# A change to a kernel

A Trainium2 kernel in raw Bass. Each change is traced through the code before it is run; then its result is given, and at the end why.

## The inputs

From the reference program:

~~~python
D_MODEL = 1024
BATCH = 1
SEQ = 256
DEPTH = 2
POOL_WINDOWS = (2, 4, 8, 16)
N_POOL_GROUPS = len(POOL_WINDOWS)
POOL_WIDTH = D_MODEL // 2
POOL_GROUP = POOL_WIDTH // N_POOL_GROUPS
POOL_OUT_GROUP = D_MODEL // N_POOL_GROUPS
ATTN_HEADS = 8
HEAD_DIM = 64
ATTN_WIDTH = ATTN_HEADS * HEAD_DIM
MOBA_BLOCK = 256
MOBA_TOPK = 3
Q_CHUNK = 16
N_BRANCHES = 2
IN_WIDTH = POOL_WIDTH + 3 * ATTN_WIDTH + N_BRANCHES * D_MODEL
PEER_HEADS = 8
PEER_NKEYS = 128
PEER_EXPERTS = PEER_NKEYS * PEER_NKEYS
PEER_QDIM = 256
PEER_HALF = PEER_QDIM // 2
PEER_TOPK = 16
TOKEN_CHUNK = 128
EPS = 1e-6
kernel_name = "hybrid_pool_moba_peer_trunk"
_drawn_inputs = setup_inputs
def setup_inputs(seed: int = 0) -> dict:
    key = jax.random.key(seed)
    ks = jax.random.split(key, 14)
    f = jnp.float32
    nrm = lambda k_, shape, s: jax.random.normal(k_, shape, f) * s
    return {
        "x": nrm(ks[0], (BATCH, SEQ, D_MODEL), 1.0),
        "mix_norm": 1.0 + nrm(ks[1], (DEPTH, D_MODEL), 0.02),
        "w_in": nrm(ks[2], (DEPTH, D_MODEL, IN_WIDTH), D_MODEL ** -0.5),
        "w_pool": nrm(ks[3], (DEPTH, N_POOL_GROUPS, POOL_GROUP, POOL_OUT_GROUP), POOL_GROUP ** -0.5),
        "pool_scale": 1.0 + nrm(ks[4], (DEPTH, D_MODEL), 0.02),
        "w_attn_up": nrm(ks[5], (DEPTH, ATTN_WIDTH, D_MODEL), ATTN_WIDTH ** -0.5),
        "w_out": nrm(ks[6], (DEPTH, D_MODEL, D_MODEL), D_MODEL ** -0.5),
        "ffn_norm": 1.0 + nrm(ks[7], (DEPTH, D_MODEL), 0.02),
        "peer_wq": nrm(ks[8], (DEPTH, D_MODEL, PEER_HEADS * PEER_QDIM), D_MODEL ** -0.5),
        "peer_keys": nrm(ks[9], (DEPTH, 2, PEER_NKEYS, PEER_HALF), PEER_HALF ** -0.5),
        "peer_u": nrm(ks[10], (DEPTH, PEER_EXPERTS, D_MODEL), D_MODEL ** -0.5),
        "peer_v": nrm(ks[11], (DEPTH, PEER_EXPERTS, D_MODEL), PEER_HEADS ** -0.5),
        "final_norm": 1.0 + nrm(ks[12], (D_MODEL,), 0.02),
    }
def setup_inputs(seed=0):
    import zlib
    import numpy as np
    out = dict(_drawn_inputs(seed))
    spreads = {}
    factors = {}
    for name, (base, spread) in spreads.items():
        noise = np.random.default_rng([zlib.crc32(name.encode()), seed]).standard_normal(out[name].shape)
        drawn = base * np.exp(spread * noise) if base else spread * noise
        out[name] = __import__('jax').numpy.asarray(drawn.astype(out[name].dtype))
    for name, factor in factors.items():
        out[name] = (out[name] * factor).astype(out[name].dtype)
    return out
~~~

## The kernel

This version passes the check below. Parts that the changes do not touch are left out, as marked.

~~~python
from contextlib import ExitStack
from math import ceil
import numpy as np
import concourse.bass as bass
from concourse import mybir
F32 = mybir.dt.float32
U32 = mybir.dt.uint32
ALU = mybir.AluOpType
ACT = mybir.ActivationFunctionType
AX = mybir.AxisListType
P = 128
S = 256
NT = S // P
D = 1024
KC = D // P
HEADS, DH = 8, 64
# ... lines 17 to 19 left out
AW = HEADS * DH
NA = AW // P
PH, NK, TOPK = 8, 128, 16
# ... lines 23 to 31 left out
CHUNK_TICKS = (5, 6, 7, 8, 9, 10, 12, 13, 14, 15, 17, 18, 20, 21, 23, 24, 25, 26, 31, 32.5, 34, 35.5,
               42, 45, 48, 51, 54, 57, 60, 63)
EASY = range(29, 46)
CW = 256
CHUNK = KC * CW
UPW = 512
C_Q, C_K, C_V, C_P, C_GATE = 0, 2, 4, 6, 8
C_UP = C_GATE + 8
C_OUT = C_UP + 2
C_PQ = C_OUT + 4
CHUNKS = C_PQ + 8
W_SLOTS = 2
HELD = 12
# ... lines 45 to 50 stand in the diff
TICKS = HK // 2
DIAGS = 3
COLS = 16
NEVER = 1 << 30
DMA_SCRATCH = 2048
OUTS = 4
# ... lines 57 to 73 stand in the diff
        c[:, C_SHORT + g * REACH:C_SHORT + (g + 1) * REACH] = w / np.minimum(np.arange(REACH) + 1, w)
    return c
def weight_chunks(w_in, w_attn_up, w_out, peer_wq):
    depth = w_in.shape[0]
    def cut(w, width):
# ... lines 79 to 81 left out
    return np.concatenate([cut(w_in, CW), cut(w_attn_up, UPW), cut(w_out, CW), cut(peer_wq, CW)], axis=1)
def sides(mix_norm, ffn_norm, peer_keys):
    depth = mix_norm.shape[0]
    gains = np.stack([mix_norm, ffn_norm], axis=1).reshape(depth, 2 * KC, P).transpose(0, 2, 1)
    return np.concatenate([peer_keys.transpose(0, 3, 1, 2).reshape(depth, P, KEYS), gains], axis=2)
def gain_rows(ffn_norm, pool_scale, final_norm):
    depth = ffn_norm.shape[0]
    rows = np.stack([ffn_norm, pool_scale, np.broadcast_to(final_norm, ffn_norm.shape)], axis=1)
    return rows.reshape(depth, G_ROWS, P)
def build(nc, consts, chunks, uv, x, side, rows, w_pool, pool_scale, out):
    depth = side.shape[0]
    windows = depth * NT
    with ExitStack() as ctx:
        def sb(name, shape, dt=F32):
            return ctx.enter_context(nc.sbuf_tensor(name, shape, dt))
        def sem(name):
            return ctx.enter_context(nc.semaphore(name))
        cst = sb("cst", [P, C_END])
        ident = cst[:, C_ID:C_ID + P]
        iota16 = cst[:, C_IOTA:C_IOTA + TOPK]
        xs = sb("xs", [P, NT * D])
        tok = sb("tok", [P, D])
        hT = sb("hT", [P, KC, P])
# ... lines 105 to 111 stand in the diff
        carry = sb("carry", [P, NG * REACH])
        carried = carry[:, :].rearrange("p (g n) -> p g n", n=REACH)
        v_sb = sb("v_sb", [P, NT * AW])
        kT = sb("kT", [P, NA, P])
        mix = sb("mix", [P, NG * (REACH + P)])
# ... lines 117 to 119 left out
        stat = sb("stat", [P, 2, 3])
# ... lines 121 to 136 left out
        buf1 = sb("buf1", [P, 2 * D])
        gates = buf1[:, :]
        pqT = score = buf1[:, :].rearrange("p (a n) -> p a n", a=NHP)
        buf2 = sb("buf2", [P, HEADS * S])
        soft = softT = buf2[:, :].rearrange("p (h n) -> p h n", h=HEADS)
        later_kT = soft[:, HEAD_PAIRS[-1][0]:HEAD_PAIRS[-1][1] + 1:2, :]
        tmp = junk = buf2[:, 0:D]
        rinv_all = buf2[:, 0:P]
# ... lines 145 to 150 stand in the diff
        arg = sb("arg", [P, 2])
        th = sb("th", [P, 2])
        wgt = sb("wgt", [P, COLS])
        diag = sb("diag", [P, DIAGS, P])
        gelu_bias = sb("gelu_bias", [P, 1])
        banks = [ctx.enter_context(nc.psum_tensor(f"bank{i}", [P, BANK], F32)) for i in range(6)]
        ybank = [ctx.enter_context(nc.psum_tensor(f"ybank{i}", [P, BANK], F32)) for i in range(2)]
        row_landed = [sem(f"row_landed{i}") for i in range(RING)]
# ... lines 159 to 164 stand in the diff
        side_in = sem("side_in")
        gains_in = sem("gains_in")
        scale_in = sem("scale_in")
        wpool_in = sem("wpool_in")
        out_in = sem("out_in")
        w_used = sem("w_used")
        bank_full = sem("bank_full")
        a_done, v_done = sem("a_done"), sem("v_done")
        ssq_done = sem("ssq_done")
        rinv_done = sem("rinv_done")
        root_done = sem("root_done")
        rinv_copied = sem("rinv_copied")
# ... lines 177 to 181 left out
        merged_done = sem("merged_done")
# ... lines 183 to 190 left out
        dot_done = sem("dot_done")
# ... lines 192 to 194 left out
        dve_summed = sem("dve_summed")
        pe_summed = sem("pe_summed")
        x_final = sem("x_final")
# ... lines 198 to 203 stand in the diff
            return buf2[:, t * D:(t + 1) * D]
        def blocks(b):
# ... lines 206 to 216 stand in the diff
            return query_tick(w, h) + (2 if w else 1.5)
        def head_tick(w, h, step):
# ... lines 219 to 225 stand in the diff
                return ()
            return (1,) if t in shared else (0, 1)
        def rows_on_vector(t):
# ... lines 229 to 239 left out
        def streamed(mixes, stream_row):
            running = [[mix, -NEVER] for mix in mixes]
            advance(running, -1)
            for t in range(windows * TICKS):
                for r in range(2):
# ... lines 245 to 254 stand in the diff
        def read(w, name):
            done = reads[job[w, name]]
            return done, sum(d is done for d in reads[:job[w, name] + 1])
        def claimed(pe, w, name, reader):
            n = len(reads)
            job[w, name] = n
            reads.append(reader)
            if n >= len(banks):
                done = reads[n - len(banks)]
                pe.wait_ge(done, sum(d is done for d in reads[:n - len(banks) + 1]))
            return banks[n % len(banks)]
        def everywhere(pe, w, row, name):
            for n in range(2):
# ... lines 268 to 272 left out
                ins.then_inc(bank_full, 1)
        def tensor_mix(pe, w):
            tile, layer = w % NT, w // NT
            sources = tile + 1
            def claim(name, reader):
                return claimed(pe, w, name, reader)
# ... lines 279 to 311 stand in the diff
                for m in range(2):
                    if m:
                        yield due(c + 1)
                    wt = weights(c + m)
                    for k in range(KC):
                        ins = pe.matmul(b[:, m * CW:(m + 1) * CW], hT[:, k, :], wt[k][:, :],
                                        start=(k == 0), stop=(k == KC - 1))
                    if m == 0:
                        through(c, ins)
                freed[w, c + 1] = filled(name, ins)
            def cols_by(c, name, n, reader=a_done):
                yield due(c)
                b = claim(name, reader)
                for m in range(n):
                    if m:
                        through(c + m - 1, ins)
                        yield due(c + m)
                    wt = weights(c + m)
                    for half in range(2):
                        lo = half * P
                        for k in range(KC):
                            if c == C_Q and m == half == 0 and k % 4 == 0:
                                pe.wait_ge(*read(w, f"h{k // 4}"))
# ... lines 335 to 340 stand in the diff
                    for k in ks:
                        if r == 0 and k in (4, 6):
                            pe.wait_ge(*read(w, f"g{k // 2 - 1}"))
                        ins = pe.matmul(b[:, 0:P], wt[k][:, r * P:(r + 1) * P], hT[:, k, :],
                                        start=(k == 0), stop=(k == KC - 1))
                    return ins
                def scores(r, b):
                    pe.wait_ge(*read(w, f"pq0{'ab'[r]}"))
                    filled(f"score0{'ab'[r]}", pe.matmul(b[:, 0:NK], pqT[:, r, :], keysT[:, r, :],
                                                         start=True, stop=True))
                filled("pq0a", side(0, claim("pq0a", a_done), range(KC)))
                a_scores, b = claim("score0a", a_done), claim("pq0b", a_done)
                side(1, b, range(4))
# ... lines 354 to 360 stand in the diff
                pe.wait_ge(x_in[w], 16)
            else:
# ... lines 363 to 376 stand in the diff
                    o, c = (hd % 2) * DH, hd // 2
                    for s in range(sources):
                        its = later_kT[o:o + DH, c // 2, (c % 2) * P:(c % 2 + 1) * P] if s else kT[o:o + DH, c, :]
                        ins = pe.matmul(b[:, m * S + s * P:m * S + (s + 1) * P], qT[o:o + DH, c, :], its,
# ... lines 381 to 385 left out
            if tile == 0 and layer:
                pe.wait_ge(gains_in, 16 * (layer + 1))
# ... lines 388 to 399 left out
            pe.wait_ge(*read(w, "p"))
            pe.wait_ge(wpool_scaled, layer + 1)
            for n in range(2):
                b = claim(f"pool{n}", v_done)
                for j in range(4):
                    g, lo = 2 * n + j // 2, (j % 2) * P
# ... lines 406 to 410 left out
            pe.wait_ge(*read(w, "soft3"))
# ... lines 412 to 420 left out
            for n in range(2):
                yield due(C_UP + n)
                if n == 0:
                    pe.wait_ge(*read(w, "o"))
                wt, b = weights(C_UP + n, UPW), claim(f"up{n}", v_done)
# ... lines 426 to 430 left out
            for n in range(OUTS):
# ... lines 432 to 434 left out
                wt, b = weights(C_OUT + n), claim(f"out{n}", x_mixed)
                for k in range(KC):
                    if n == 0 and k % 4 == 0:
                        pe.wait_ge(merged_done, 2 * w + k // 4 + 1)
# ... lines 439 to 448 left out
            pe.wait_ge(*read(w, "g0"))
            if tile == 0:
                pe.wait_ge(side_in, 16 * (layer + 1))
            if w == 0:
                first_query()
            else:
# ... lines 455 to 461 stand in the diff
                pe.wait_ge(*read(w, f"pq{h}"))
                b = claim(f"score{h}", a_done)
                for r in range(2):
# ... lines 465 to 470 stand in the diff
            everywhere(pe, windows, G_FINAL, "final")
        def tensor_row(pe, t, r):
            w, n = t // TICKS, t % TICKS
            if n == r == 0:
                pe.wait_ge(x_final, 2 * w)
            last = w == windows - 1
            if last and n == TICKS // 2 and r == 0:
                pe.wait_ge(x_mixed, OUTS * windows)
# ... lines 479 to 491 left out
        def scalar_mix(act, w):
            tile, layer = w % NT, w // NT
            width = (tile + 1) * P
            def copy_out(name, dst, view=blocks, func=ACT.Copy, scale=1.0):
                act.activation(dst, view(filled_bank(act, w, name)), func, scale=scale).then_inc(a_done, 1)
            def flat(b):
                return b[:, :]
            def first(n):
                return lambda b: b[:, 0:n * P].rearrange("p (k n) -> p k n", n=P)
# ... lines 501 to 513 stand in the diff
                    act.wait_ge(expert_ready, experts_of(w - 1, 2 * c + 1))
                copy_out(f"gate{c}", gates[:, c * BANK:(c + 1) * BANK], flat, ACT.Tanh, 0.5)
            def exps(n):
                for hd in HEAD_PAIRS[n]:
                    act.wait_ge(smax_done, HEADS * w + HEAD_ORDER.index(hd) + 1)
                    act.activation(soft[:, hd, 0:width], soft[:, hd, 0:width], ACT.Exp, bias=smax[:, hd:hd + 1],
                                   accum_out=ssum[:, hd:hd + 1]).then_inc(exp_done, 1)
            def normalise(lo):
                act.wait_ge(srec_done, w + 1)
                for hd in range(lo, lo + 2):
                    act.activation(soft[:, hd, 0:width], soft[:, hd, 0:width], ACT.Copy,
                                   scale=srec[:, hd:hd + 1]).then_inc(soft_done, 1)
            def soft_out(n):
                copy_out(f"soft{n}", softT[:, 2 * n:2 * n + 2, 0:width],
# ... lines 528 to 550 stand in the diff
            exps(1)
            yield when(w, 15)
            if tile:
                act.wait_ge(carry_made, layer + 1)
                act.activation(reached[:, :, 0:REACH], carried, ACT.Copy)
# ... lines 556 to 558 left out
            act.activation(reached[:, :, REACH:], blocks(filled_bank(act, w, "p")), ACT.Copy).then_inc(p_copied, 1)
# ... lines 560 to 585 left out
            copy_out("o", oT[:, :, :])
            yield when(w, 26)
            gate(3)
            yield when(w, 30)
# ... lines 590 to 596 stand in the diff
            turned(1)
            yield when(w, 40.5)
            turned(2)
            yield when(w, 41)
# ... lines 601 to 607 stand in the diff
                copy_out("pq0a", pqT[:, 0:1, :], first(1))
                root(1)
                copy_out("score0a", score[:, 0:1, :], first(1), scale=stat[:, 1, 2:3])
                copy_out("pq0b", pqT[:, 1:2, :], first(1))
                copy_out("score0b", score[:, 1:2, :], first(1), scale=stat[:, 1, 2:3])
            else:
                root(1)
            for h in range(0 if w else 1, PH):
                yield score_tick(w, h) - (0 if w else 0.5)
                copy_out(f"pq{h}", pqT[:, 2 * h:2 * h + 2, :], first(2))
                yield score_tick(w, h) + (1 if w else 0.5)
# ... lines 619 to 624 stand in the diff
                           accum_out=gsum[:, 0:1]).then_inc(top_exp, 1)
        def scalar_tops(act, w):
            for h in range(0 if w else 1, PH):
# ... lines 628 to 633 left out
        def scalar_row(act, t, r):
            w, n = t // TICKS, t % TICKS
            c = (2 * t + r) % COLS
            if n % (TOPK // 2) == r == 0:
                act.wait_ge(prob_ready, PH * w + n // (TOPK // 2) + 1)
            act.wait_ge(dot_done, 2 * t + r + 1)
# ... lines 640 to 657 left out
            act.activation(diag[:, nth % DIAGS, :], ident, ACT.Copy, scale=wgt[:, c:c + 1]).then_inc(diag_done, 1)
        steps = [0]
        def step(ins):
            ins.then_inc(dve_step, 1)
            steps[0] += 1
# ... lines 663 to 669 stand in the diff
            dve.reciprocal(mean, mean).then_inc(rinv_done, 1)
        def vector_mix(dve, w):
            tile, layer = w % NT, w // NT
            width = (tile + 1) * P
            def bank(name):
                return filled_bank(dve, w, name)
# ... lines 676 to 700 left out
            def maximum():
                dve.tensor_scalar(cmax[:, :], cv[:, 0:1], -1.0, None, ALU.mult).then_inc(cmax_done, 1)
            def sum_search(h, eight):
                cand = score[:, 2 * h:2 * h + 2, :].rearrange("p a k -> p (a k)")
                if eight == 0:
                    all_sums(cand.rearrange("p (i j) -> p i j", i=TOPK), TOPK)
                    if PH * w + h:
                        dve.wait_ge(top_exp, PH * w + h)
# ... lines 709 to 723 left out
            def experts(h, lo, n):
# ... lines 725 to 728 left out
                dve.tensor_scalar(expert[:, h * TOPK + lo:h * TOPK + lo + n], picked[:, 0, these],
                                  float(layer * EXPERTS), None, ALU.add).then_inc(expert_ready, 1)
            def one_hot(h):
                return score[:, 2 * h:2 * h + 2, :].rearrange("p a (k i) -> p (a k) i", i=TOPK)
            def first_experts():
                for r in range(2):
                    dve.wait_ge(*read(w, f"score0{'ab'[r]}"))
# ... lines 736 to 744 left out
            def weigh_heads(h):
                mine = prob[:, h * TOPK:(h + 1) * TOPK]
                dve.wait_ge(top_exp, PH * w + h + 1)
# ... lines 748 to 771 stand in the diff
                b = bank(f"qk{n}")
                for m, hd in enumerate(heads):
                    slope = 2.0 ** (-8.0 * (hd + 1) / HEADS)
                    ins = dve.scalar_tensor_tensor(
                        out=soft[:, hd, 0:width], in0=cst[:, C_SHORT - width:C_SHORT],
                        scalar=slope, in1=b[:, m * S:m * S + width], op0=ALU.mult, op1=ALU.add)
                ins.then_inc(v_done, 1)
                dve.wait_ge(*read(w, f"qk{n}"))
# ... lines 780 to 795 left out
            if tile == 0:
                for g, wide in enumerate(WINDOWS):
                    lo = REACH - wide + 1
# ... lines 799 to 802 left out
            for g, wide in enumerate(WINDOWS):
                lo = REACH - wide + 1
                ins = dve.scalar_tensor_tensor(out=mT[:, g, :], in0=reached[:, g, lo:lo + P], scalar=1.0 / wide,
                                               in1=b[:, g * P:(g + 1) * P], op0=ALU.mult, op1=ALU.subtract)
            ins.then_inc(v_done, 1)
            if tile == 0:
                yield when(w, 18)
                dve.wait_ge(wpool_in, 16 * (layer + 1))
# ... lines 811 to 831 left out
            for n in range(2):
# ... lines 833 to 836 left out
                dve.scalar_tensor_tensor(out=tmp[:, cols], in0=gates[:, D + n * BANK:D + (n + 1) * BANK], scalar=1.0,
                                         in1=bank(f"up{n}")[:, :], op0=ALU.add, op1=ALU.mult).then_inc(v_done, 1)
                settle(dve)
                dve.wait_ge(*read(w, f"up{n}"))
                dve.tensor_tensor(merged[:, cols], merged[:, cols], tmp[:, cols], ALU.add).then_inc(merged_done, 1)
            for n in range(OUTS):
                yield when(w, 33 + 1.5 * n)
                part = x_of(tile)[:, n * CW:(n + 1) * CW]
                dve.scalar_tensor_tensor(out=part, in0=bank(f"out{n}")[:, 0:CW], scalar=0.5, in1=part,
                                         op0=ALU.mult, op1=ALU.add).then_inc(x_mixed, 1)
            yield when(w, 42)
            if w == 0:
                dve.wait_ge(x_mixed, OUTS)
                dve.scalar_tensor_tensor(out=tmp, in0=x_of(tile), scalar=1.0, in1=x_of(tile), op0=ALU.mult,
                                         op1=ALU.mult, accum_out=stat[:, 1, 0:1]).then_inc(ssq_done, 1)
# ... lines 852 to 864 left out
            for h in range(0 if w else 1, PH):
                yield head_tick(w, h, 0) - 0.5
                dve.wait_ge(*read(w, f"score{h}"))
# ... lines 868 to 877 left out
                pick_side(1, 0, TOPK, one_hot(h))
                experts(h, 0, TOPK)
                weigh_heads(h)
# ... lines 881 to 888 stand in the diff
                                         in1=filled_bank(dve, w, f"gain{n}")[:, :], op0=ALU.mult,
                                         op1=ALU.mult).then_inc(v_done, 1)
            dve.wait_ge(*read(w, "gain1"))
        def dot(dve, g):
            at = g % COLS
            dve.wait_ge(row_landed[g % RING], 16 * (g // RING + 1))
            dve.scalar_tensor_tensor(out=ring[:, g % RING, 0:D], in0=ring[:, g % RING, 0:D], scalar=1.0,
                                     in1=tok[:, :], op0=ALU.mult, op1=ALU.mult,
                                     accum_out=dots[:, at:at + 1]).then_inc(dot_done, 1)
        def weighted(dve, t, r):
# ... lines 899 to 905 left out
            dve.scalar_tensor_tensor(out=total, in0=ring[:, (2 * t + r) % RING, D:2 * D], scalar=wgt[:, c:c + 1],
                                     in1=total, op0=ALU.mult, op1=ALU.add).then_inc(dve_summed, 1)
        def close(dve, w):
            dve.wait_ge(dve_summed, vector_rows(TICKS * (w + 1)))
            dve.wait_ge(pe_summed, tensor_rows(TICKS * (w + 1)))
            for m in range(2):
                part = x_of(w % NT)[:, m * BANK:(m + 1) * BANK]
                dve.tensor_tensor(part, part, ybank[m][:, :], ALU.add).then_inc(x_final, 1)
        def close_last(dve):
            t = windows * TICKS - 1
            dve.wait_ge(pe_summed, tensor_rows(t))
            for r in range(2):
# ... lines 918 to 921 left out
                for m in range(2):
                    part = x_of((windows - 1) % NT)[:, m * BANK:(m + 1) * BANK]
                    ins = dve.scalar_tensor_tensor(
# ... lines 925 to 927 left out
                    if r:
                        ins.then_inc(x_final, 1)
# ... lines 930 to 941 left out
        def final_scalar(act, tile):
# ... lines 943 to 953 left out
            act.activation(normed(tile)[:, 0:BANK], normed(tile)[:, 0:BANK], ACT.Copy,
                           scale=stat[:, tile, 2:3]).then_inc(normed_a, 1)
        def final_vector(dve, tile):
# ... lines 957 to 964 left out
            dve.wait_ge(root_done, 2 * windows + tile + 1)
            dve.wait_ge(gained, 2 * tile + 2)
            dve.tensor_scalar(normed(tile)[:, BANK:D], normed(tile)[:, BANK:D], stat[:, tile, 2:3], None,
                              ALU.mult).then_inc(normed_v, 1)
# ... lines 969 to 971 left out
        with nc.Block(no_gpsimd_drain=True) as block:
# ... lines 973 to 977 left out
            def _(act):
                act.dma_start(cst[:, 0:C_DIST], consts[:, 0:C_DIST]).then_inc(ident_in, 16)
                act.dma_start(beside[:, :], side[0]).then_inc(side_in, 16)
                act.dma_start(gains[:, :], rows[0]).then_inc(gains_in, 16)
# ... lines 982 to 997 left out
            def _(pool):
                for g in range(windows * HK):
                    w, at = g // HK, g % HK
                    if g == 0:
                        pool.wait_ge(expert_ready, 1)
                    elif g == 8:
# ... lines 1004 to 1009 stand in the diff
                            pool.wait_ge(pe_summed, tensor_rows(t) + rows_on_tensor(t).index(r) + 1)
                        else:
                            pool.wait_ge(dve_summed, vector_rows(t) + rows_on_vector(t).index(r) + 1)
# ... lines 1013 to 1015 left out
                    ).then_inc(row_landed[g % RING], 16)
            @block.sync
            def _(sp):
                def chunk(w, c):
                    if c in HELD_CHUNKS:
                        if w % NT:
                            return
                        if w:
# ... lines 1024 to 1038 stand in the diff
                    sp.wait_ge(bank_full, job[NT * layer - 1, f"score{PH - 1}"] + 1)
# ... lines 1040 to 1065 stand in the diff
                        sp.wait_ge(done, t + 1)
                        sp.dma_start(out[0, t * P:(t + 1) * P, cols], normed(t)[:, cols]).then_inc(out_in, 16)
                sp.wait_ge(out_in, 16 * 2 * NT)
def kernel(**inputs):
    import concourse.bacc as bacc
# ... lines 1071 to 1084 stand in the diff
    for name, v in laid.items():
        v = np.ascontiguousarray(v)
        arrays[f"in_{name}"] = v
# ... lines 1088 to 1092 left out
~~~

## The check

Each version is built for the chip and then run in the instruction-level simulator with its race detector on. The run must end, and the outputs must be finite and agree with the reference within bounds. A version can fail by a data race, a semaphore race, a deadlock, NaN or inf, wrong values, a read of memory that it has not written, or a refusal by the build. The simulator fills memory that was never written with NaN and refuses most reads of bytes that still belong to an earlier tile.

## Change 1, to the kernel above

~~~diff
--- before.py
+++ after.py
@@ -45,6 +45,7 @@
 HELD_CHUNKS = range(C_UP, C_UP + HELD)
 SLOT_CHUNKS = [c for c in range(CHUNKS) if c not in HELD_CHUNKS]
 EARLY = C_UP
+NEXT_CHUNKS = (C_K, C_K + 1, C_V, C_V + 1)
 HEAD_PAIRS = [(hd, hd + 2) for hd in range(HEADS) if hd % 4 < 2]
 HEAD_ORDER = [hd for heads in HEAD_PAIRS for hd in heads]
 RING = 7
@@ -57,17 +58,19 @@
 REACH = max(WINDOWS)
 C_ID = 0
 C_IOTA = C_ID + P
-C_DIST = C_IOTA + TOPK
+C_GAIN = C_IOTA + TOPK
+C_DIST = C_GAIN + 2 * KC
 C_SHORT = C_DIST + S
 C_END = C_SHORT + NG * REACH
 G_FFN, G_POOL, G_FINAL = 0, KC, 2 * KC
 G_ROWS = 3 * KC
 KEYS = 2 * NK
 SIDE = KEYS + 2 * KC
-def constants():
+def constants(gains):
     c = np.zeros((P, C_END), np.float32)
+    c[:, C_GAIN:C_DIST] = gains
     c[:, C_ID:C_ID + P] = np.eye(P, dtype=np.float32)
-    c[:, C_IOTA:C_IOTA + TOPK] = np.arange(TOPK)
+    c[:, C_IOTA:C_GAIN] = np.arange(TOPK)
     q, k = np.arange(P)[:, None] + (NT - 1) * P, np.arange(S)[None, :]
     c[:, C_DIST:C_SHORT] = np.where(k <= q, k - q, MASKED)
     for g, w in enumerate(WINDOWS):
@@ -105,7 +108,8 @@
         gains = sb("gains", [G_ROWS, P])
         beside = sb("beside", [P, SIDE])
         keysT = beside[:, 0:KEYS].rearrange("p (a n) -> p a n", a=2)
-        gainT = beside[:, KEYS:].rearrange("p (n k) -> p n k", n=2)
+        first_gainT = cst[:, C_GAIN:C_DIST].rearrange("p (n k) -> p n k", n=2)
+        later_gainT = beside[:, KEYS:].rearrange("p (n k) -> p n k", n=2)
         wpool = sb("wpool", [P, NG, GOUT])
         held = sb("held", [P, HELD, CHUNK])
         wring = sb("wring", [P, W_SLOTS, CHUNK])
@@ -145,6 +149,8 @@
         merged = buf2[:, D:2 * D]
         mergedT = merged.rearrange("p (k n) -> p k n", n=P)
         ring = sb("ring", [P, RING, 2 * D])
+        next_hT_made = ring[:, 0, D:2 * D].rearrange("p (k n) -> p k n", n=P)
+        next_hT = buf1[:, D:2 * D].rearrange("p (k n) -> p k n", n=P)
         dots = sb("dots", [P, COLS])
         half_p = sb("half_p", [P, COLS])
         sq = sb("sq", [P, 2])
@@ -159,6 +165,8 @@
         held_landed = [sem(f"held_landed{i}") for i in range(HELD)]
         w_landed = [sem(f"w_landed{i}") for i in range(W_SLOTS)]
         early_landed = [sem(f"early_landed{i}") for i in range(1, RING)]
+        gain_spread = sem("gain_spread")
+        next_moved = sem("next_moved")
         x_in = [sem(f"x_in{t}") for t in range(NT)]
         ident_in = sem("ident_in")
         tables_in = sem("tables_in")
@@ -198,6 +206,8 @@
         gained = sem("gained")
         normed_a, normed_v = sem("normed_a"), sem("normed_v")
         bias_set = sem("bias_set")
+        def gain_of(layer):
+            return later_gainT if layer else first_gainT
         def x_of(tile):
             return xs[:, tile * D:(tile + 1) * D]
         def normed(t):
@@ -206,11 +216,18 @@
             return b[:, :].rearrange("p (k n) -> p k n", n=P)
         def when(w, tick):
             return TICKS * (w - 1) + MIX_START + tick
-        first_heads = [(-10, -8, -0.5), (1, 2, 3), (4, 5, 6), (8, 9, 10), (12, 13, 15), (17, 18, 20), (21, 23, 24),
+        first_heads = [(-10, -8, -0.5), (1, 2, 3), (6, 7, 8), (9, 10, 11), (12, 13, 15), (17, 18, 20), (21, 23, 24),
                        (26, 27, 29)]
         later_heads = (46.5, 52, 57, 63, 68.5, 74, 79, 84)
         last_heads = (46.5, 52, 63, 70, 77, 84, 91, 98)
-        first_queries = (-19, -17, -15, 0, 1.5, 3, 4.5, 6)
+        first_queries = (-19, -17, 2, 3.5, 5, 6.5, 8, 9.5)
+        second_queries = (9, 10)
+        def chunk_tick(w, c):
+            if w == 1 and c < C_K:
+                return when(w, second_queries[c])
+            return when(w, CHUNK_TICKS[c])
+        def after_queries(w, tick):
+            return when(w, tick + 4 if w == 1 else tick)
         def query_tick(w, h):
             return when(w, CHUNK_TICKS[C_PQ + h]) if w else first_queries[h]
         def score_tick(w, h):
@@ -219,7 +236,9 @@
             if w == 0:
                 return first_heads[h][step]
             return when(w, (last_heads if w == windows - 1 else later_heads)[h] + 2 * step)
-        shared = {when(w, ceil(n)) for w in range(1, windows) for n in (*CHUNK_TICKS, *EASY)} | {ceil(n) for n in first_queries}
+        shared = {ceil(chunk_tick(w, c)) for w in range(1, windows) for c in range(CHUNKS)
+                  if w > 1 or c not in NEXT_CHUNKS}
+        shared |= {when(w, n) for w in range(1, windows) for n in EASY} | {ceil(n) for n in first_queries}
         shared |= {TICKS * w for w in range(1, windows)}
         def rows_on_tensor(t):
             if t == windows * TICKS - 1:
@@ -245,10 +264,17 @@
                     stream_row(t, r)
                     advance(running, t - (1 - r) / 2)
         job, reads, freed = {}, [], {}
-        def slot_turn(w, c):
-            return w * len(SLOT_CHUNKS) + SLOT_CHUNKS.index(c) - EARLY
         def early(w, c):
-            return w == 0 and c < EARLY
+            return w == 0 and c < EARLY or w == 1 and c in NEXT_CHUNKS
+        slot_order = [(w, c) for w in range(windows) for c in SLOT_CHUNKS if not early(w, c)]
+        slot_turns = {use: n for n, use in enumerate(slot_order)}
+        def early_place(w, c):
+            if w == 0:
+                return c % (RING - 1), c // (RING - 1)
+            i = RING - 1 - len(NEXT_CHUNKS) + NEXT_CHUNKS.index(c)
+            return i, len(range(i, EARLY, RING - 1))
+        def norm_turn(m):
+            return {1: 2, 2: 1}.get(m, m)
         def filled_bank(engine, w, name):
             engine.wait_ge(bank_full, job[w, name] + 1)
             return banks[job[w, name] % len(banks)]
@@ -279,33 +305,33 @@
             def filled(name, ins):
                 ins.then_inc(bank_full, 1)
                 return bank_full, job[w, name] + 1
-            def turn(name, reader, lo, n):
+            def turn(name, reader, lo, n, of=tile):
                 b = claim(name, reader)
                 for j in range(n):
-                    ins = pe.transpose(b[:, j * P:(j + 1) * P], x_of(tile)[:, (lo + j) * P:(lo + j + 1) * P], ident)
+                    ins = pe.transpose(b[:, j * P:(j + 1) * P], x_of(of)[:, (lo + j) * P:(lo + j + 1) * P], ident)
                 filled(name, ins)
             def turn_mixed(n):
                 lo, blocks_ = ((0, 4), (4, 2), (6, 2))[n]
                 pe.wait_ge(x_mixed, OUTS * w + (lo + blocks_) // 2)
                 turn(f"g{n}", a_done, lo, blocks_)
-            def weights(c, width=CW):
+            def weights(c, width=CW, w=w):
                 def split(rows):
                     return [rows[:, lo:lo + width] for lo in range(0, rows.shape[1], width)]
                 if c in HELD_CHUNKS:
                     pe.wait_ge(held_landed[c - C_UP], 16 * (layer + 1))
                     return split(held[:, c - C_UP, :])
                 if early(w, c):
-                    turn, i = divmod(c, RING - 1)
-                    pe.wait_ge(early_landed[i], 16 * (turn + 1))
+                    i, before = early_place(w, c)
+                    pe.wait_ge(early_landed[i], 16 * (before + 1))
                     return split(ring[:, i + 1, :])
-                n = slot_turn(w, c)
+                n = slot_turns[w, c]
                 pe.wait_ge(w_landed[n % W_SLOTS], 16 * (n // W_SLOTS + 1))
                 return split(wring[:, n % W_SLOTS, :])
-            def through(c, ins):
+            def through(c, ins, w=w):
                 ins.then_inc(w_used, 1)
                 freed[w, c] = (w_used, sum(s is w_used for s, _ in freed.values()) + 1)
             def due(c):
-                return query_tick(w, c - C_PQ) if c >= C_PQ else when(w, CHUNK_TICKS[c])
+                return query_tick(w, c - C_PQ) if c >= C_PQ else chunk_tick(w, c)
             def rows_by(c, name, reader):
                 yield due(c)
                 b = claim(name, reader)
@@ -335,6 +361,29 @@
                             ins = pe.matmul(b[:, m * CW + lo:m * CW + lo + P], wt[k][:, lo:lo + P], hT[:, k, :],
                                             start=(k == 0), stop=(k == KC - 1))
                 freed[w, c + n - 1] = filled(name, ins)
+            def next_keys_values():
+                pe.wait_ge(next_moved, 1)
+                b = claimed(pe, 1, "k", a_done)
+                for m in range(2):
+                    wt = weights(C_K + m, w=1)
+                    for lo in range(0, CW, P):
+                        for k in range(KC):
+                            ins = pe.matmul(b[:, m * CW + lo:m * CW + lo + P], wt[k][:, lo:lo + P], next_hT[:, k, :],
+                                            start=(k == 0), stop=(k == KC - 1))
+                    if m == 0:
+                        through(C_K, ins, w=1)
+                ins.then_inc(bank_full, 1)
+                freed[1, C_K + 1] = bank_full, job[1, "k"] + 1
+                b = claimed(pe, 1, "v", a_done)
+                for m in range(2):
+                    wt = weights(C_V + m, w=1)
+                    for k in range(KC):
+                        ins = pe.matmul(b[:, m * CW:(m + 1) * CW], next_hT[:, k, :], wt[k][:, :],
+                                        start=(k == 0), stop=(k == KC - 1))
+                    if m == 0:
+                        through(C_V, ins, w=1)
+                ins.then_inc(bank_full, 1)
+                freed[1, C_V + 1] = bank_full, job[1, "v"] + 1
             def first_query():
                 wt = weights(C_PQ)
                 def side(r, b, ks):
@@ -354,7 +403,7 @@
                 scores(0, a_scores)
                 freed[w, C_PQ] = filled("pq0b", side(1, b, range(4, KC)))
                 scores(1, claim("score0b", a_done))
-            yield when(w, 3)
+            yield after_queries(w, 3)
             if w == 0:
                 pe.wait_ge(ident_in, 16)
             if w < NT:
@@ -363,14 +412,23 @@
                 pe.wait_ge(x_final, 2 * (w - NT + 1))
             turn("h0", v_done, 0, 4)
             turn("h1", v_done, 4, 4)
-            pe.wait_ge(root_done, 2 * w + 1)
-            b = claim("rinv", rinv_copied)
-            filled("rinv", pe.matmul(b[:, 0:P], stat[:, 0, 2:3].to_broadcast([P, P]), ident, start=True, stop=True))
+            def spread_rinv(name, m):
+                pe.wait_ge(root_done, norm_turn(m) + 1)
+                b = claim(name, rinv_copied)
+                filled(name, pe.matmul(b[:, 0:P], stat[:, 0, 2:3].to_broadcast([P, P]), ident, start=True, stop=True))
+            spread_rinv("rinv", 2 * w)
+            if w == 0:
+                pe.wait_ge(x_in[1], 16)
+                turn("next0", v_done, 0, 4, of=1)
+                turn("next1", v_done, 4, 4, of=1)
             yield from cols_by(C_Q, "q", 2)
-            yield from cols_by(C_K, "k", 2)
-            yield from rows_by(C_V, "v", a_done)
-            yield when(w, 11)
-            pe.wait_ge(*read(w, "k"))
+            if w == 0:
+                spread_rinv("next_rinv", 2)
+            if w != 1:
+                yield from cols_by(C_K, "k", 2)
+                yield from rows_by(C_V, "v", a_done)
+            yield when(w, 11.5 if w == 1 else 11)
+            pe.wait_ge(*read(w, "q" if w == 1 else "k"))
             for n, heads in enumerate(HEAD_PAIRS):
                 b = claim(f"qk{n}", v_done)
                 for m, hd in enumerate(heads):
@@ -455,7 +513,7 @@
                 pe.wait_ge(*read(w, "g2"))
             for h in range(0 if w else 1, PH):
                 yield from cols_by(C_PQ + h, f"pq{h}", 1)
-                if h == (PH - 3 if w else 1):
+                if w and h == PH - 3:
                     pe.wait_ge(gains_in, 16 * (layer + 1))
                     everywhere(pe, w, G_FFN, "gain")
                 yield score_tick(w, h)
@@ -465,6 +523,8 @@
                     ins = pe.matmul(b[:, r * NK:(r + 1) * NK], pqT[:, 2 * h + r, :], keysT[:, r, :],
                                     start=True, stop=True)
                 filled(f"score{h}", ins)
+                if w == 0 and h == 1:
+                    next_keys_values()
         def tensor_final(pe):
             yield TICKS * (windows - 1) + 46
             pe.wait_ge(gains_in, 16 * depth)
@@ -501,13 +561,19 @@
             def squares(n):
                 act.activation(junk, x_of(tile), ACT.Square, accum_out=stat[:, n, 0:1]).then_inc(ssq_done, 1)
             def root(n):
-                act.wait_ge(rinv_done, 2 * w + n + 1)
+                act.wait_ge(rinv_done, norm_turn(2 * w + n) + 1)
                 act.activation(stat[:, n, 2:3], stat[:, n, 1:2], ACT.Sqrt).then_inc(root_done, 1)
-                act.wait_ge(root_done, 2 * w + n + 1)
+                act.wait_ge(root_done, norm_turn(2 * w + n) + 1)
+            def next_norm():
+                act.wait_ge(x_in[1], 16)
+                act.activation(gates[:, 0:D], x_of(1), ACT.Square, accum_out=stat[:, 0, 0:1]).then_inc(ssq_done, 1)
+                act.wait_ge(bank_full, job[0, "rinv"] + 1)
+                act.wait_ge(rinv_done, norm_turn(2) + 1)
+                act.activation(stat[:, 0, 2:3], stat[:, 0, 1:2], ACT.Sqrt).then_inc(root_done, 1)
             def turned(n):
                 b = filled_bank(act, w, f"g{n}")
                 for j, k in enumerate((range(4), range(4, 6), range(6, 8))[n]):
-                    ins = act.activation(hT[:, k, :], b[:, j * P:(j + 1) * P], ACT.Copy, scale=gainT[:, 1, k:k + 1])
+                    ins = act.activation(hT[:, k, :], b[:, j * P:(j + 1) * P], ACT.Copy, scale=gain_of(layer)[:, 1, k:k + 1])
                 ins.then_inc(a_done, 1)
             def gate(c):
                 if w:
@@ -528,23 +594,33 @@
                          lambda b: b[:, :].rearrange("p (h n) -> p h n", n=S)[:, :, 0:width])
             if w == 0:
                 act.activation(warm[:, 0:1], gelu_bias[:, :], ACT.Sqrt)
-            yield when(w, 1)
-            if w < NT:
-                act.wait_ge(x_in[w], 16)
-            else:
-                act.wait_ge(x_final, 2 * (w - NT + 1))
-            squares(0)
-            yield when(w, 2)
-            root(0)
-            yield when(w, 8)
+            def keys(w):
+                if w % NT == 0:
+                    act.activation(kT[:, :, :], blocks(filled_bank(act, w, "k")), ACT.Copy).then_inc(a_done, 1)
+                else:
+                    act.activation(later_kT, filled_bank(act, w, "k")[:, :].rearrange("p (a n) -> p a n", n=S),
+                                   ACT.Copy).then_inc(a_done, 1)
+            def values(w):
+                mine = v_sb[:, w % NT * AW:(w % NT + 1) * AW]
+                act.activation(mine, filled_bank(act, w, "v")[:, :], ACT.Copy).then_inc(a_done, 1)
+            if w != 1:
+                yield when(w, 1)
+                if w == 0:
+                    act.wait_ge(x_in[0], 16)
+                else:
+                    act.wait_ge(x_final, 2 * (w - NT + 1))
+                squares(0)
+                yield when(w, 2)
+                root(0)
+                if w == 0:
+                    next_norm()
+            yield when(w, 11 if w == 1 else 8)
             copy_out("q", qT[:, :, :], scale=DH ** -0.5)
-            yield when(w, 10)
-            if tile == 0:
-                copy_out("k", kT[:, :, :])
-            else:
-                copy_out("k", later_kT, lambda b: b[:, :].rearrange("p (a n) -> p a n", n=S))
-            yield when(w, 12)
-            copy_out("v", v_sb[:, tile * AW:(tile + 1) * AW], flat)
+            if w != 1:
+                yield when(w, 10)
+                keys(w)
+                yield when(w, 12)
+                values(w)
             yield when(w, 14)
             exps(0)
             yield when(w, 14.5)
@@ -590,7 +666,12 @@
             if w == 0:
                 act.activation(warm[:, 1:2], gelu_bias[:, :], ACT.Sqrt)
             yield when(w, 38)
-            if tile == 0:
+            if w == 0:
+                act.wait_ge(ident_in, 16)
+                act.wait_ge(merged_done, 2)
+                act.wait_ge(*read(w, "next1"))
+                act.activation(next_hT, next_hT_made, ACT.Copy).then_inc(next_moved, 1)
+            elif tile == 0:
                 act.wait_ge(side_in, 16 * (layer + 1))
             turned(0)
             yield when(w, 39)
@@ -601,7 +682,10 @@
             if w:
                 act.wait_ge(x_mixed, OUTS * (w + 1))
                 act.wait_ge(merged_done, 2 * (w + 1))
-                act.wait_ge(*read(w - 1, "gain1"))
+                if w == 1:
+                    act.wait_ge(dot_done, 1)
+                else:
+                    act.wait_ge(*read(w - 1, "gain1"))
                 squares(1)
             yield when(w, 43)
             if w == 0:
@@ -619,6 +703,9 @@
                 copy_out(f"score{h}", score[:, 2 * h:2 * h + 2, :], first(2), scale=stat[:, 1, 2:3])
                 if w == 0 and h == 1:
                     top(act, 0, 0)
+                    keys(1)
+                    yield 1
+                    values(1)
         def top(act, w, h):
             act.wait_ge(cmax_done, PH * w + h + 1)
             act.activation(prob[:, h * TOPK:(h + 1) * TOPK], cv[:, :], ACT.Exp, bias=cmax[:, 0:1],
@@ -663,7 +750,7 @@
         def settle(dve):
             dve.wait_ge(dve_step, steps[0])
         def inverse_mean(dve, m):
-            dve.wait_ge(ssq_done, m + 1)
+            dve.wait_ge(ssq_done, norm_turn(m) + 1)
             mean = stat[:, m % 2, 1:2]
             step(dve.tensor_scalar(mean, stat[:, m % 2, 0:1], 1.0 / D, EPS, ALU.mult, ALU.add))
             settle(dve)
@@ -748,24 +835,35 @@
                 step(dve.reciprocal(gsum[:, :], gsum[:, :]))
                 settle(dve)
                 dve.tensor_scalar(mine, mine, gsum[:, 0:1], 0.5, ALU.mult, ALU.mult).then_inc(prob_ready, 1)
-            yield when(w, 2)
-            inverse_mean(dve, 2 * w)
-            yield when(w, 4.5)
-            if tile == 0:
-                dve.wait_ge(side_in, 16 * (layer + 1))
-            dve.tensor_copy(rinv_all[:, :], bank("rinv")[:, 0:P]).then_inc(rinv_copied, 1)
-            dve.wait_ge(*read(w, "rinv"))
-            for half in range(2):
-                if half:
-                    yield when(w, 5)
-                b = bank(f"h{half}")
+            def copy_rinv(name):
+                dve.tensor_copy(rinv_all[:, :], bank(name)[:, 0:P]).then_inc(rinv_copied, 1)
+                dve.wait_ge(*read(w, name))
+            def norm_half(dst, name, half):
+                b = bank(f"{name}{half}")
                 for j in range(4):
                     k = 4 * half + j
-                    ins = dve.scalar_tensor_tensor(out=hT[:, k, :], in0=b[:, j * P:(j + 1) * P],
-                                                   scalar=gainT[:, 0, k:k + 1], in1=rinv_all[:, :],
+                    ins = dve.scalar_tensor_tensor(out=dst[:, k, :], in0=b[:, j * P:(j + 1) * P],
+                                                   scalar=gain_of(layer)[:, 0, k:k + 1], in1=rinv_all[:, :],
                                                    op0=ALU.mult, op1=ALU.mult)
                 ins.then_inc(v_done, 1)
-            if w == 0:
+            if w != 1:
+                yield when(w, 2)
+                inverse_mean(dve, 2 * w)
+            yield after_queries(w, 4.5)
+            if w == 0:
+                dve.wait_ge(ident_in, 16)
+            elif tile == 0:
+                dve.wait_ge(side_in, 16 * (layer + 1))
+            copy_rinv("rinv")
+            norm_half(hT, "h", 0)
+            yield after_queries(w, 5)
+            norm_half(hT, "h", 1)
+            if w == 0:
+                inverse_mean(dve, 2)
+                copy_rinv("next_rinv")
+                norm_half(next_hT_made, "next", 0)
+                norm_half(next_hT_made, "next", 1)
+                dve.wait_ge(*read(w, "next1"))
                 dve.wait_ge(tables_in, 16)
             for n, heads in enumerate(HEAD_PAIRS):
                 yield when(w, 13 + n / 2)
@@ -881,8 +979,14 @@
         def hand_over(dve, w):
             if w:
                 dve.wait_ge(dot_done, HK * w)
-            dve.wait_ge(root_done, 2 * w + 2)
+            dve.wait_ge(root_done, norm_turn(2 * w + 1) + 1)
             dve.wait_ge(x_mixed, OUTS * (w + 1))
+            if w == 0:
+                dve.wait_ge(gain_spread, 16)
+                step(dve.scalar_tensor_tensor(out=tok[:, :], in0=x_of(0), scalar=stat[:, 1, 2:3], in1=tok[:, :],
+                                              op0=ALU.mult, op1=ALU.mult))
+                settle(dve)
+                return
             for n in range(2):
                 cols = slice(n * BANK, (n + 1) * BANK)
                 dve.scalar_tensor_tensor(out=tok[:, cols], in0=x_of(w % NT)[:, cols], scalar=stat[:, 1, 2:3],
@@ -1004,6 +1108,10 @@
                         pool.wait_ge(expert_ready, 2)
                     elif at % TOPK == 0:
                         pool.wait_ge(expert_ready, experts_of(w, at // TOPK))
+                    if g == 0:
+                        pool.wait_ge(next_moved, 1)
+                    if RING - len(NEXT_CHUNKS) <= g < RING:
+                        pool.wait_ge(*freed[1, NEXT_CHUNKS[g - RING]])
                     if g >= RING:
                         t, r = divmod(g - RING, 2)
                         if r in rows_on_tensor(t):
@@ -1024,15 +1132,14 @@
                             sp.wait_ge(*freed[w - 1, c])
                         dst, landed = held[:, c - C_UP, :], held_landed[c - C_UP]
                     elif early(w, c):
-                        i = c % (RING - 1)
-                        if c >= RING - 1:
-                            sp.wait_ge(*freed[w, c - RING + 1])
+                        i, before = early_place(w, c)
+                        if before:
+                            sp.wait_ge(*freed[0, i + (before - 1) * (RING - 1)])
                         dst, landed = ring[:, i + 1, :], early_landed[i]
                     else:
-                        n = slot_turn(w, c)
+                        n = slot_turns[w, c]
                         if n >= W_SLOTS:
-                            was_in, was = divmod(n - W_SLOTS + EARLY, len(SLOT_CHUNKS))
-                            sp.wait_ge(*freed[was_in, SLOT_CHUNKS[was]])
+                            sp.wait_ge(*freed[slot_order[n - W_SLOTS]])
                         dst, landed = wring[:, n % W_SLOTS, :], w_landed[n % W_SLOTS]
                     sp.dma_start(dst, chunks[w // NT, c, :, :]).then_inc(landed, 16)
                 def heads(layer):
@@ -1040,26 +1147,30 @@
                     sp.dma_start(beside[:, :], side[layer]).then_inc(side_in, 16)
                     sp.wait_ge(bank_full, job[NT * layer - 1, "gain1"] + 1)
                     sp.dma_start(gains[:, :], rows[layer]).then_inc(gains_in, 16)
-                sp.dma_start(x_of(0), x[0, 0:P, :]).then_inc(x_in[0], 16)
+                for t in range(NT):
+                    sp.dma_start(x_of(t), x[0, t * P:(t + 1) * P, :]).then_inc(x_in[t], 16)
                 for w in range(windows):
                     tile, layer = w % NT, w // NT
                     for c in range(CHUNKS):
                         if tile == 0 and layer and c == 0:
                             heads(layer)
-                        chunk(w, c)
+                        if w != 1 or c not in NEXT_CHUNKS:
+                            chunk(w, c)
                         if w == 0 and c == C_V:
                             sp.dma_start(cst[:, C_DIST:], consts[:, C_DIST:]).then_inc(tables_in, 16)
                         if tile == 0 and c == C_P:
                             if layer:
                                 sp.wait_ge(bank_full, job[w - 1, "pool1"] + 1)
                                 sp.wait_ge(*read(w - 1, "pool1"))
-                            sp.dma_start(wpool[:, :, :], w_pool[layer].rearrange("g c o -> c g o")
-                                         ).then_inc(wpool_in, 16)
+                            sp.dma_start(wpool[:, :, :], w_pool[layer]).then_inc(wpool_in, 16)
                             if layer == 0:
                                 sp.dma_start(ring[:, 0, 0:D], pool_scale[0:1, :].to_broadcast([P, D])
                                              ).then_inc(scale_in, 16)
-                        if w == 0 and c == C_PQ:
-                            sp.dma_start(x_of(1), x[0, P:, :]).then_inc(x_in[1], 16)
+                    if w == 0:
+                        for c in NEXT_CHUNKS:
+                            chunk(1, c)
+                        spread = rows[0:1, G_FFN:G_FFN + KC, :].rearrange("o k n -> o (k n)").to_broadcast([P, D])
+                        sp.dma_start(tok[:, :], spread).then_inc(gain_spread, 16)
                 for t in range(NT):
                     for n, done in enumerate((normed_a, normed_v)):
                         cols = slice(n * BANK, (n + 1) * BANK)
@@ -1071,14 +1182,15 @@
     from concourse.bass_utils import run_bass_kernel_spmd
     nc = bacc.Bacc("TRN2", target_bir_lowering=False, num_devices=1, dynamic_dma_scratch_size=DMA_SCRATCH)
     a = {n: np.asarray(v) for n, v in inputs.items()}
+    side = sides(a["mix_norm"], a["ffn_norm"], a["peer_keys"])
     laid = {
-        "consts": constants(),
+        "consts": constants(side[0, :, KEYS:]),
         "chunks": weight_chunks(a["w_in"], a["w_attn_up"], a["w_out"], a["peer_wq"]),
         "uv": np.concatenate([a["peer_u"], a["peer_v"]], axis=2).reshape(-1, 2 * D),
         "x": a["x"],
-        "side": sides(a["mix_norm"], a["ffn_norm"], a["peer_keys"]),
+        "side": side,
         "rows": gain_rows(a["ffn_norm"], a["pool_scale"], a["final_norm"]),
-        "w_pool": a["w_pool"],
+        "w_pool": a["w_pool"].transpose(0, 2, 1, 3),
         "pool_scale": a["pool_scale"],
     }
     arrays, args = {}, []
~~~

### Trace

1. Hunks in order.
   - Constants: `NEXT_CHUNKS` = (2,3,4,5) added. `cst` gains 16 columns (`C_GAIN`).
   - Tiles: `gainT` splits into `first_gainT` (in `cst`) and `later_gainT` (in `beside`). New views `next_hT_made` = `ring[:,0,D:2D]` and `next_hT` = `buf1[:,D:2D]`. New semaphores `gain_spread` and `next_moved`.
   - Ticks: `first_heads`, `first_queries`, `chunk_tick`, `after_queries` and `shared`.
   - Weights: `early`, `slot_order`, `early_place`. Norms: `norm_turn`.
   - TensorE: `next0`, `next1`, `next_rinv` and `next_keys_values`; gain banks dropped for w=0.
   - ScalarE: `next_norm`, `keys`, `values` and the move into `next_hT`.
   - VectorE: `norm_half`, a second norm at w=0, and `hand_over` scaling `tok`.
   - Pool waits; SP order; host layouts of `consts` and `w_pool`.

2. `norm_turn` exchanges counts 1 and 2. ScalarE issues `root(0)`, `next_norm`, `root(1)` of w=0, then `root(1)` of w=1, so `root_done` is 1, 2, 3, 4. The waits for m=0,2,1,3 are 1, 2, 3, 4. `ssq_done` runs likewise: two ScalarE squares, then VectorE's at tick 42 of w=0. `rinv_done` follows `inverse_mean(0)`, `(2)`, then m=1.

3. Can `next_norm` overwrite `stat[:,0,*]` too soon? `root(0)` ends by waiting for its own Sqrt, itself behind `rinv_done`, so columns 0 and 1 are spent. Column 2 is read by the `rinv` matmul, and `act.wait_ge(bank_full, job[0, "rinv"] + 1)` precedes the new Sqrt.

4. Banks at w=0: h0=0, h1=1, rinv=2, next0=3, next1=4, q=5, next_rinv=6, k=7, v=8, qk0=9. `next_rinv` waits for reader 0 and qk0 for reader 3. VectorE increments `v_done` as h0, h1, next0, next1, the claim order. `next_rinv` needs `root_done` 2, which needs VectorE past h1 and `x_in[1]`, and SP now issues both x loads first. No cycle. `rinv_all` is rewritten after the `settle` in `inverse_mean(2)`.

5. `ring[:,0,D:2D]` is written in full by two `norm_half` calls. `pool_scale` lands in columns 0:D and early chunks in slots 1 to 6, so they are disjoint. Gather g=0 gets `pool.wait_ge(next_moved, 1)`.

6. `next_hT` lies over gates 2 and 3. The move waits for `merged_done` 2, after VectorE's last gate read, and for `read(w, "next1")`. It also lies over heads 4..7 of `pqT` (256 columns a head). The first such write is the pq4 copy, behind `bank_full` of pq4. TensorE issues pq4 after `next_keys_values`, and matmuls complete in program order by the Trainium skill's TensorE page. Closed.

7. Early places: with `RING - 1` = 6, chunks 2..5 of w=1 get i=2,3,4,5, ring slots 3..6. `len(range(i,16,6))` is 3,3,2,2, so the landed waits are 64,64,48,48. SP waits for `freed[0,14]`, `[0,15]`, `[0,10]`, `[0,11]`, the last users of those slots. Pool g=3..6 indexes `NEXT_CHUNKS[-4..-1]`, the matching slot each time. Slots 1 and 2 are ordered through `expert_ready`, downstream of all w=0 early chunks.

8. Does SP block before issuing the four chunks that `next_keys_values` needs at tick -15.5? Held is `range(16, 28)`, so w=0 uses the slot ring only for 28 and 29, turns 0 and 1, below `W_SLOTS`; neither waits. Held chunks have no wait at w=0. The four chunks and the `tok` load follow before (1,0), turn 2, which waits for `freed[0,28]`. No deadlock.

9. `a_done` order: TensorE claims pq1, score1, k, v, pq2; ScalarE does pq1, score1, `top`, `keys(1)`, `values(1)`, pq2. They match. `values` sits at tick 1, but the gathers need only `bank_full` of v, not its copy. pq4 reuses k's bank and score4 v's, claimed at ticks 5 and 6.5, later than tick 1.

10. Can w=1's q claim now fall among the w=0 heads? `MIX_START` is left out. Old values: q claim at M+5 against the score7 claim at 7.5, q copy M+8 against 8. New: M+9 against 11, and M+11 against 11.5. The claim gap grows by 0.5. Correct `a_done` pairing in the original needs M of at least 2.5, which also satisfies the new copy order. `hT` rewriting by VectorE follows `rinv`, issued at M+7 against pq7 at 9.5; formerly M+3 against 6. That margin also improves.

11. `keys(1)` writes `later_kT`, heads 5 and 7 of `buf2`, columns 1280..1535 and 1792..2047. The region was `merged`; the out matmuls that consume its results precede the last g bank that ScalarE already read. Afterwards printed writers touch only `rinv_all` and `tmp` in 0:D until the soft writes. Soft 5 and 7 wait for bank qk3, filled by the matmuls that read `later_kT`. TensorE now waits for "q", a later `a_done` count than k and v.

12. `tok`: the broadcast of rows 0..7 is the 1024 ffn gains. `hand_over` waits for `gain_spread` 16, `root_done` 3 and `x_mixed` 4, then settles before the dots. No gain bank is claimed at w=0 and no `v_done` is raised, so counts agree. The replaced ScalarE wait, `dot_done` 1, follows that settle, so `stat[:,1,*]` is free. `job[1,"gain1"]` still exists for SP's reload.

13. Removed `side_in` waits on ScalarE and VectorE at w=0: their gains now come from `cst[:,0:C_DIST]`, covered by `ident_in`; TensorE keeps `side_in` for `keysT`. For layer 1 both still wait for 32.

14. Slots for w=1 are 0,1,6..15,28,29 in TensorE's order, and `freed[slot_order[n - 2]]` names the previous occupant. The w=1 NEXT entries never enter the slot ring.

15. Heads 2 and 3 have experts by ticks 8 and 11, while rows need them at 16 and 24, with the pool 3.5 ticks ahead.

16. Host: `w_pool` transposed to (depth, c, g, o) is [128,4,256], the shape of `wpool`. `side[0,:,KEYS:]` is [128,16], filling `C_GAIN:C_DIST`. SBUF grows 64 bytes; the full total cannot be formed from the printed lines.

17. The riskiest new access is `next_hT` in `buf1`, shared with gates and later heads. `act.wait_ge(merged_done, 2)` closes one side and the `bank_full` wait of pq4 the other. Left-out lines remain a small doubt over scratch use of `buf2` and the 64 bytes. No fault was found, so the forecast is a pass.

Verdict before the run: it passes the check (chance of passing: 85 in 100).

### Result

The version passed the check.

## Why change 1 passed

A near version failed with a data race:

~~~text
RaceCondition: Single-core race (core 0)
READ(mix) without proper synchronization with prior op WRITE(mix) which is Activation instruction #247, but this READ is only synchronized with Activation instructions through #246.
Prior Instruction I-4199 : ACT Activation wait:S[bank_full]>=58 out=[dt.float32@mix_set:[[576, 128], [1, 512]]] in=[dt.float32@bank3_set:[[512, 128], [1, 512]], 0, 0.125, 0] func=ActivationFunctionType.Copy  update:S[a_done]++1
[cut]
~~~

From that version to this one:

~~~diff
--- before.py
+++ after.py
@@ -429,5 +429,5 @@
                 yield from rows_by(C_V, "v", a_done)
             yield when(w, 11.5 if w == 1 else 11)
-            pe.wait_ge(*read(w, "k"))
+            pe.wait_ge(*read(w, "q" if w == 1 else "k"))
             for n, heads in enumerate(HEAD_PAIRS):
                 b = claim(f"qk{n}", v_done)
~~~

The easiest break was at w == 1, in the qk matmuls that read `qT[o:o + DH, c, :]`. In the old order ScalarE copied q, then k, so `pe.wait_ge(*read(w, "k"))` reached an `a_done` count that already included the q copy.

This change moves `keys(1)` and `values(1)` to just after the w=0 head-1 score copy. The w=1 q copy comes at `yield when(w, 11 if w == 1 else 8)`, so k's count is now smaller than q's and waiting for it says nothing about q. `"q" if w == 1 else "k"` restores the order; q's count also covers k and v.

The near version kept "k". Its message names an ACT Copy into `mix` with scale 0.125, which is `DH ** -0.5` for DH = 64. It waits for `bank_full` 58, so it reads job 57, and 57 mod 6 is bank 3, as printed. The reading instruction is not named; likely it is the first w=1 qk matmul. The reader was ordered only through ACT #246, one short of the q copy #247.

The rule, from code and message: where one engine raises a counting semaphore, a wait on it does not cover that engine's instructions after the awaited count.

On a chip. No chip run of this version is shown, and a pass in the simulator leaves that open.

The trace in hindsight. The forecast was right. 

Step 11 decided it: "TensorE now waits for "q", a later `a_done` count than k and v". It used that line to cover `later_kT` and never said that it orders the q copy before the qk reads of `qT`, which is what the near version lost. Step 17 named `next_hT` as the riskiest access instead.

Step 10 rested on the left-out `MIX_START`, and step 11 covered only the printed writers of `buf2`. Step 16 could not total SBUF. The pass settles these doubts for this build and simulator.

To carry over. When a change moves one producer earlier on an engine whose completions share a counting semaphore, list every operand that the old wait on that producer covered. Then check that the awaited count still includes each of those writes.
